# A change to a kernel

A Trainium2 kernel in raw Bass. Each change is traced through the code before it is run; then its result is given, and at the end why.

## The inputs

From the reference program:

~~~python
D_MODEL = 1024
BATCH = 1
SEQ = 256
DEPTH = 1
GRID_W = 64
CTX_LEN = 256
HEAD_DIM = 64
ROPE_THETA = 10000.0
NORM_EPS = 1e-6
Q_BLOCK = 128
DIFF_HEADS = 4
DIFF_V_DIM = 2 * HEAD_DIM
DIFF_WIDTH = DIFF_HEADS * DIFF_V_DIM
GQA_Q_HEADS = 8
GQA_KV_HEADS = 2
GQA_GROUP = GQA_Q_HEADS // GQA_KV_HEADS
GQA_WIDTH = GQA_Q_HEADS * HEAD_DIM
MIX_WIDTH = DIFF_WIDTH + GQA_WIDTH
GQA_KV_WIDTH = GQA_KV_HEADS * HEAD_DIM
IN_COLS = 3 * DIFF_WIDTH + GQA_WIDTH + 2 * GQA_KV_WIDTH
_IN_SPLITS = (DIFF_WIDTH, 2 * DIFF_WIDTH, 3 * DIFF_WIDTH,
              3 * DIFF_WIDTH + GQA_WIDTH, 3 * DIFF_WIDTH + GQA_WIDTH + GQA_KV_WIDTH)
PEER_HEADS = 8
PEER_N_KEYS = 128
PEER_N_EXPERTS = PEER_N_KEYS * PEER_N_KEYS
PEER_QUERY_DIM = 256
PEER_HALF = PEER_QUERY_DIM // 2
PEER_TOPK = 16
PEER_CHUNK = 128
DEPTH_2 = 2
MIX_WIDTH_2 = D_MODEL
FOURIER_WIDTH = MIX_WIDTH_2 // 2
N_HEADS = (MIX_WIDTH_2 - FOURIER_WIDTH) // HEAD_DIM
N_KV_HEADS = 2
KV_GROUP = N_HEADS // N_KV_HEADS
BLOCK = 128
def setup_inputs(seed=0):
    out = dict(first_inputs(seed))
    for name, value in second_inputs(seed + 1).items():
        if name != "x":
            out[name + "_2"] = value
    return out
def setup_inputs(seed=0):
    import zlib
    import numpy as np
    out = dict(_drawn_inputs(seed))
    spreads = {}
    factors = {'norm1_g': 8.0,
     'norm2_g': 8.0,
     'diff_lq1': 8.0,
     'diff_lq2': 3.224,
     'diff_subln_g': 7.713,
     'gqa_q_norm_g': 8.0,
     'gqa_k_norm_g': 8.0,
     'peer_wq': 3.511,
     'peer_subkeys': 3.488,
     'peer_u': 3.946,
     'peer_v': 3.521,
     'norm1_2': 3.694,
     'b_fourier_2': 3.774,
     'q_norm_2': 8.0,
     'k_norm_2': 8.0,
     'sink_2': 8.0,
     'g_fourier_out_2': 6.167,
     'g_attn_out_2': 5.327,
     'norm2_2': 5.524,
     'conv_b_2': 5.462}
    for name, (base, spread) in spreads.items():
        noise = np.random.default_rng([zlib.crc32(name.encode()), seed]).standard_normal(out[name].shape)
        drawn = base * np.exp(spread * noise) if base else spread * noise
        out[name] = __import__('jax').numpy.asarray(drawn.astype(out[name].dtype))
    for name, factor in factors.items():
        out[name] = (out[name] * factor).astype(out[name].dtype)
    return out
~~~

## The kernel

This version passes the check below. Parts that the changes do not touch are left out, as marked.

~~~python
from contextlib import ExitStack
import numpy as np
import concourse.bass as bass
from concourse import mybir
F32 = mybir.dt.float32
F32R = mybir.dt.float32r
U32 = mybir.dt.uint32
ALU = mybir.AluOpType
ACT = mybir.ActivationFunctionType
AX = mybir.AxisListType
P = 128
D = 1024
S = 256
NC = S // P
KD = D // P
EPS = 1e-6
HD = 64
# ... lines 18 to 23 left out
NKEY = 128
LAYERS = 2
# ... lines 26 to 31 stand in the diff
MOD_A = 4
MODA_ORDER = (0, 2, 1, 3)
# ... lines 34 to 43 left out
IP = sum(IN_PIECES)
def in_end(b):
# ... lines 46 to 55 stand in the diff
    + [(7 + UP + j, min(4, FT - 4 * j)) for j in range(DOWN)]
WO_AT = [(5 + n, 2 * half + q) for half in range(2) for n in range(2) for q in range(2)]
# ... lines 58 to 62 left out
P_O, P_UP, P_DOWN = slot_end(2), slot_end(6), slot_end(6 + UP)
assert slot_end(5) == P_O + 6
# ... lines 65 to 71 stand in the diff
STAGES = NC * PH
# ... lines 73 to 79 stand in the diff
    for name, w in widths.items():
        out[name] = (at, w)
# ... lines 82 to 89 left out
TB = 4
# ... lines 91 to 98 left out
        self.eng, self.sem, self.passed, self.base, self.n = eng, sem, passed, 0, 0
    def run(self, ins, settle=False):
        ins.then_inc(self.sem, 1)
        self.n += 1
        self.eng.wait_ge(self.sem, self.base + self.n)
        if settle:
            self.eng.sem_inc(self.passed, 1)
    def enter(self, var, per):
        self.start, self.per = self.base + self.n, per
# ... lines 108 to 111 left out
def program(nc, x, ctx, const, lpar, b1w, wq, sk, uv, lw, out):
    with ExitStack() as stack:
        def sb(name, shape, dt=F32):
            return stack.enter_context(nc.sbuf_tensor(name, shape, dt))
        def sem(name):
            return stack.enter_context(nc.semaphore(name))
        ring = sb("ring", [P, RING, SLOT])
        with nc.sbuf_tensor("arena", [P, 82 * 256], F32) as arena, nc.sbuf_tensor("hT", [P, KD, S], F32) as hT, \
                nc.sbuf_tensor("skb", [P, 2 * PH * NKEY], F32) as skb, nc.sbuf_tensor("wqb", [P, KD, 256], F32) as wqb:
            pass
        arena_r = sb("arena_r", [P, 82 * 256], F32R)
# ... lines 123 to 131 left out
        sm = sb("sm", [P, 512])
        ids = sb("ids", [P, 2, TOPK], U32)
# ... lines 134 to 139 stand in the diff
            a = of[:, kb * 256:kb * 256 + n]
            if len(shape) == 2:
                return a.rearrange("p (a b) -> p a b", a=shape[0])
            if len(shape) == 3:
                return a.rearrange("p (a b c) -> p a b c", a=shape[0], b=shape[1])
            return a
        def con(name):
            at, w = CO[name]
            return cst[:, at:at + w]
        def lpv(name):
            at, w = LO[name]
            return lp[:, at:at + w]
# ... lines 152 to 202 left out
        urow = area(8, NC, FW)
        qraw2 = area(12, NC, 512)
        kraw2 = area(16, NC, 128)
        qrow2 = area(17, NC, 512)
        krow2 = area(21, NC, 128)
        vrow2 = area(22, NC, 128)
        sqq2 = area(23, NC, 512)
# ... lines 210 to 220 stand in the diff
        hL = area(44, KD, S, of=arena_r)
        actH = area(0, FT, S, of=arena_r)
        actL = area(22, FT, S, of=arena_r)
        conv = area(52, 2, 2, S)
# ... lines 225 to 231 stand in the diff
        sil2 = small(8, 4)
        modc = small(48, 2)
# ... lines 234 to 240 left out
        rstd = small(32)
# ... lines 242 to 265 left out
        rope_t2 = [area(53, 512), area(55, 512)]
# ... lines 267 to 276 left out
        tile_done, tile_act, tile_dve = sem("tile_done"), sem("tile_act"), sem("tile_dve")
# ... lines 278 to 299 left out
        w_hi, w_lo, piece_used = sem("w_hi"), sem("w_lo"), sem("piece_used")
        stile_done, hi_out, lo_out = sem("stile_done"), sem("hi_out"), sem("lo_out")
        mix_tile, mix_hi, mix_lo = sem("mix_tile"), sem("mix_hi"), sem("mix_lo")
        act_prod, act_hi = sem("act_prod"), sem("act_hi")
        l_sc, l_masked, l_mx, l_exp, l_pt, l_pto, l_pv, l_pvo = (sem(n) for n in (
            "l_sc", "l_masked", "l_mx", "l_exp", "l_pt", "l_pto", "l_pv", "l_pvo"))
# ... lines 306 to 311 stand in the diff
            return ring[:, n % RING, :].rearrange("p (k n) -> p k n", k=KD)
        def lslot(j):
            return ring[:, (B1_SLOTS + j) % RING, :]
        def wait_slot(eng, n):
            eng.wait_ge(slot_in[n % RING], 16 * (n // RING + 1))
        def wait_lslot(eng, l, j):
            n = B1_SLOTS + j
            eng.wait_ge(slot_in[n % RING], l * (16 * LSLOTS // RING) + 16 * (n // RING + 1))
# ... lines 320 to 323 left out
        def transposes(pe, g0, tiles, off=0, base=0):
# ... lines 325 to 384 left out
        def row_tiles(rows, n=NC):
# ... lines 386 to 411 left out
        def out_high(act, *pieces):
            for p in pieces:
# ... lines 414 to 417 left out
                nc.scalar.activation(wHo[p % PIECES], out_raw(p), ACT.Copy).then_inc(wo_hi, 1)
# ... lines 419 to 424 left out
            return [[(hT[:, k, :], 0, 256, sc2[:, k:k + 1], modc[:, 24 + k, 0:1])] for k in range(KD)]
        def ops_lqk():
# ... lines 427 to 433 stand in the diff
        def weight_high(act, l, *pieces):
            for p in pieces:
                j, q = PIECE_AT[p]
                if q == 0:
                    wait_lslot(act, l, j)
                if p >= PIECES:
                    act.wait_ge(piece_used, l * PL + p - PIECES + 1)
                if P_O <= p < P_UP:
                    for kk in range(2):
                        cols_, k = slice(kk * 512, (kk + 1) * 512), 2 * q + kk
                        last = nc.scalar.activation(wH[p % PIECES][:, cols_], piece_raw(p)[:, cols_], ACT.Copy,
                                                    scale=lpv("gmix")[:, k:k + 1])
                    last.then_inc(w_hi, 1)
                    continue
                nc.scalar.activation(wH[p % PIECES], piece_raw(p), ACT.Copy).then_inc(w_hi, 1)
        def weight_rest(dve, l, *pieces):
            for p in pieces:
                dve.wait_ge(w_hi, l * PL + p + 1)
                if P_O <= p < P_UP:
                    for kk in range(2):
                        cols_, k = slice(kk * 512, (kk + 1) * 512), 2 * PIECE_AT[p][1] + kk
                        last = nc.vector.scalar_tensor_tensor(wL[p % PIECES][:, cols_], piece_raw(p)[:, cols_],
                                                              lpv("gmix")[:, k:k + 1],
                                                              wH[p % PIECES][:, cols_].bitcast(F32),
                                                              ALU.mult, ALU.subtract)
                    last.then_inc(w_lo, 1)
                    continue
                nc.vector.tensor_tensor(wL[p % PIECES], piece_raw(p), wH[p % PIECES].bitcast(F32), ALU.subtract)\
                    .then_inc(w_lo, 1)
# ... lines 463 to 471 left out
        def mix_part(dst, i):
            half, c, bank = MIX_TILES[i]
            return dst[:, 4 * half:4 * half + 4, c * P:(c + 1) * P], ps[:, bank, :].rearrange("p (k n) -> p k n", k=4)
        def mix_high(act, l, i):
            dst, src = mix_part(mixH, i)
            act.wait_ge(mix_tile, l * 4 + i + 1)
            nc.scalar.activation(dst, src, ACT.Copy).then_inc(mix_hi, 1)
        def mix_rest(dve, l, i):
            dst, src = mix_part(mixL, i)
            dve.wait_ge(mix_hi, l * 4 + i + 1)
            nc.vector.tensor_tensor(dst, src, mix_part(mixH, i)[0].bitcast(F32), ALU.subtract).then_inc(mix_lo, 1)
# ... lines 483 to 502 left out
        def heads_norm1(dve, V, run, variance, newton, rotate, cos1, sin1, rt, piece):
# ... lines 504 to 509 left out
            for raw, r0, nh, gain in ((gqraw, 0, 16, "gqn"), (gkraw, 16, 8, "gkn")):
                r3 = raw.rearrange("p c (h d) -> p (c h) d", d=HD)
# ... lines 512 to 526 left out
        def _(sp):
            head = CO["lam"][0]
            sp.dma_start(cst[:, 0:head], const[:, 0:head]).then_inc(const_in, 16)
            def b1_used(n):
                if n < MOD_A:
                    sp.wait_ge(a_raw, n + 1)
                    sp.wait_ge(a_lo, 2 * (n + 1))
                elif n in IN_SLOT:
                    sp.wait_ge(in_lo, in_end(IN_SLOT.index(n)))
                elif n in MODB_SLOT:
                    sp.wait_ge(mod_sum, KD * (MODB_SLOT.index(n) + 1))
                else:
# ... lines 539 to 552 stand in the diff
            for n in range(B1_SLOTS):
                if n >= RING:
                    b1_used(n - RING)
                w = 2048 if n == IN_SLOT[1] else SLOT
                sp.dma_start(ring[:, n % RING, 0:w], b1w[n, :, 0:w]).then_inc(slot_in[n % RING], 16)
                if n == 1:
                    sp.dma_start(ctxr, ctx.rearrange("(c p) d -> p c d", p=P)).then_inc(ctx_in, 16)
                    sp.dma_start(xr[:, :, :], x.rearrange("(c p) d -> p c d", p=P)).then_inc(x_in, 16)
                if n == MOD_A + 1:
                    sp.dma_start(cst[:, head:CW], const[:, head:CW]).then_inc(const2_in, 16)
            sp.dma_start(lps[:, :, :], lpar.rearrange("l p n -> p l n")).then_inc(lpar_in, 16)
            sp.wait_ge(modcol_done, MOD_A + MOD_B)
            sp.dma_start(wqb[:, :, :], wq[0, :, :].rearrange("p (k n) -> p k n", k=KD)).then_inc(wq_in, 16)
            sp.wait_ge(in_used, IP)
# ... lines 567 to 617 left out
        def _(pe):
# ... lines 619 to 863 left out
            with pe.Fori(0, LAYERS) as l:
# ... lines 865 to 868 left out
                def group(bank, w, lhs, rhs, n):
                    for k in range(n):
                        last = nc.tensor.matmul(ps[:, bank, 0:w], lhs(k), rhs(k), start=(k == 0), stop=(k == n - 1))
                    return last
                def split_tiles(g0, rows):
                    for k in range(KD):
                        g = g0 + k
                        if g % KD >= TB:
                            pe.wait_ge(lo_out, l * S_TILES + g - TB + 1)
                        for c in range(NC):
# ... lines 879 to 892 stand in the diff
                        if g0 is not None:
                            pe.wait_ge(lo_out, l * S_TILES + g0 + (q + 1) * kp)
                        products(p0 + q, [
# ... lines 896 to 905 left out
                for f in range(4):
# ... lines 907 to 948 stand in the diff
                def lvalues(m):
                    pe.wait_ge(l_pto, l * 8 + m + 1)
                    if m >= 1:
                        pe.wait_ge(l_pvo, l * 8 + m)
                    for g in range(2):
                        for kc in range(NC):
                            last = nc.tensor.matmul(ps[:, 4, g * HD:(g + 1) * HD],
                                                    PT2[:, m % 2, (2 * g + kc) * P:(2 * g + kc + 1) * P],
                                                    vrow2[:, kc, g * HD:(g + 1) * HD], start=(kc == 0), stop=(kc == 1))
                    last.then_inc(l_pv, 1)
                def turned(m):
                    pe.wait_ge(l_exp, l * 8 + m + 1)
                    if m >= 2:
                        pe.wait_ge(l_pto, l * 8 + m - 1)
                    for g in range(2):
                        for kc in range(NC):
                            at = (2 * g + kc) * P
                            last = nc.tensor.transpose(ps[:, 6 + m % 2, at:at + P], E2[:, m % 2, at:at + P], ident)
                    last.then_inc(l_pt, 1)
# ... lines 968 to 1019 stand in the diff
                    if ft >= 2:
                        pe.wait_ge(up_conv, l * 2 * FT + 2 * (ft - 2) + 2)
                    for t in range(2):
# ... lines 1023 to 1025 left out
                        for k in range(KD):
                            if ft == 0 and t == 0:
                                pe.wait_ge(lo_out, l * S_TILES + S_NORM2 + max(k + 1, TB + 1))
# ... lines 1029 to 1042 left out
        def _(act):
            chain = Chain(act, act_step, passed)
# ... lines 1045 to 1211 left out
            with act.Fori(0, LAYERS) as l:
# ... lines 1213 to 1223 left out
                for b in range(3):
# ... lines 1225 to 1227 left out
                    for c in range(NC):
                        src = ps[:, 4 + (2 * b + c) % 4, :]
                        if b == 0:
                            nc.scalar.activation(qraw2[:, c, :], src, ACT.Copy).then_inc(lproj_out, 1)
                        elif b == 1:
                            nc.scalar.activation(kraw2[:, c, :], src[:, 0:128], ACT.Copy)
                            nc.scalar.activation(vrow2[:, c, :], src[:, 128:256], ACT.Copy).then_inc(lproj_out, 1)
                        else:
                            nc.scalar.activation(urow[:, c, :], src, ACT.Copy).then_inc(lproj_out, 1)
                    if b == 1:
                        act.wait_ge(lproj_out, l * 6 + 4)
                        nc.scalar.activation(sqk2, kraw2, ACT.Square)
                        nc.scalar.activation(sqq2, qraw2, ACT.Square).then_inc(sq_done, 1)
                        weight_high(act, l, 8, 9)
                        roots(20, l * 4 + 7)
                        table(ACT.Exp)
# ... lines 1244 to 1251 stand in the diff
                        act.wait_ge(l_pt, l * 8 + m - 1)
                    for g in range(2):
                        nc.scalar.activation(E2[:, m % 2, g * S:(g + 1) * S], S2[:, m % 2, g * S:(g + 1) * S], ACT.Exp,
                                             bias=nmx[:, m % 2, g:g + 1], accum_out=zs[:, m % 2, g:g + 1])
# ... lines 1256 to 1284 stand in the diff
                roots(2, l * 4 + 9)
                table(ACT.Silu)
                tiles_high(act, l, S_NORM2, hH, lpv("n2"))
                weight_high(act, l, P_UP + 2)
                cv = lpv("conv").rearrange("p (f n) -> p f n", n=8)
                def gate(ft):
                    act.wait_ge(up_conv, l * 2 * FT + 2 * ft + 2)
                    if ft >= 2:
                        act.wait_ge(act_ready, l * FT + ft - 1)
                    nc.scalar.activation(sig[:, ft % 2, :], conv[:, ft % 2, 0, :], ACT.Silu).then_inc(silu_done, 1)
                def act_high(ft):
                    act.wait_ge(act_prod, l * FT + ft + 1)
                    nc.scalar.activation(actH[:, ft, :], sig[:, ft % 2, :], ACT.Copy).then_inc(act_hi, 1)
# ... lines 1298 to 1317 left out
        def _(dve):
            chain = Chain(dve, dve_step, passed)
# ... lines 1320 to 1330 left out
            def rotate(dst, src, cos, sin, nh, parts, t):
                half = HD // parts // 2
# ... lines 1333 to 1343 left out
                else:
                    s3 = src.rearrange("p (h s d) -> p h s d", s=2, d=half)
# ... lines 1346 to 1558 left out
            def products(n, c, ends=ENDS):
                for g, end in enumerate(ends):
                    start = ends[g - 1] if g else 0
                    for k in range(start, end):
                        dve.wait_ge(pair_in[k], 16 * n + 16)
                        V.tensor_tensor_reduce(out=urows[k], in0=urows[k], in1=hrow[:, c, :],
                                               scale=1.0, scalar=0.0, op0=ALU.mult, op1=ALU.add,
                                               accum_out=dots[:, c, k:k + 1]).then_inc(dots_ready, 1)
                        if k == start and g > 0:
                            weights(n, c, g - 1, ends)
                    if g == 0:
                        dve.wait_ge(prob_done, n + 1)
                        run(V.reciprocal(pz[:, c, 2:3], pz[:, c, 1:2]))
                weights(n, c, len(ends) - 1, ends)
# ... lines 1573 to 1601 left out
                run(V.scalar_tensor_tensor(xr[:, c, :], xr[:, c, :], rstd[:, c:c + 1], con("fg"), ALU.mult, ALU.mult))
            dve.wait_ge(lpar_in, 16)
            cos2 = con("cos2").rearrange("p (c d) -> p c d", c=2)
            sin2 = con("sin2").rearrange("p (c d) -> p c d", c=2)
            mask = con("mask").rearrange("p (c n) -> p c n", c=2)
            dve.sem_inc(l_x, 1)
            with dve.Fori(0, LAYERS) as l:
# ... lines 1609 to 1621 left out
                dve.wait_ge(l_par, l + 1)
# ... lines 1623 to 1641 stand in the diff
                leave(dve, ops_at(), T_BASE + L_AT, 1, off)
                leave(dve, ops_lqk(), T_BASE + L_QK, 1, off)
                def lrows(m):
                    c, j = m // 4, m % 4
                    dve.wait_ge(l_pv, l * 8 + m + 1)
                    for g in range(2):
                        last = V.tensor_scalar(mixr[:, c, 512 + (2 * j + g) * HD:512 + (2 * j + g + 1) * HD],
                                               ps[:, 4, g * HD:(g + 1) * HD], rz[:, m % 2, g:g + 1], None, ALU.mult)
                    last.then_inc(l_pvo, 1)
                def fourier_rows(c):
                    dve.wait_ge(l_yf, 2 * l + c + 1)
                    V.tensor_tensor(mixr[:, c, 0:512], ps[:, 5, :], lpv("bf"), ALU.add).then_inc(l_yfo, 1)
                sink = lpv("sink").rearrange("p (j g) -> p j g", g=2)
                def lmax(m):
                    c, j = m // 4, m % 4
                    dve.wait_ge(l_sc, l * 8 + m + 1)
# ... lines 1658 to 1664 stand in the diff
                    run(V.tensor_reduce(nmx[:, m % 2, :], s3, AX.X, ALU.max))
# ... lines 1666 to 1669 left out
                for m in range(8):
# ... lines 1671 to 1673 left out
                    run(V.tensor_tensor(rz[:, m % 2, :], zs[:, m % 2, :], zk[:, m % 2, :], ALU.add))
                    run(V.reciprocal(rz[:, m % 2, :], rz[:, m % 2, :]))
                    if m + 2 < 8:
# ... lines 1677 to 1714 stand in the diff
                tiles_rest(dve, l, S_NORM2, hL, hH, lpv("n2"))
                weight_rest(dve, l, P_UP + 2)
                cv = lpv("conv").rearrange("p (f n) -> p f n", n=8)
                def gated_value(ft):
                    dve.wait_ge(silu_done, l * FT + ft + 1)
                    V.tensor_tensor(sig[:, ft % 2, :], sig[:, ft % 2, :], conv[:, ft % 2, 1, :], ALU.mult)\
                        .then_inc(act_prod, 1)
                def act_rest(ft):
                    dve.wait_ge(act_hi, l * FT + ft + 1)
                    V.tensor_tensor(actL[:, ft, :], sig[:, ft % 2, :], actH[:, ft, :].bitcast(F32), ALU.subtract)\
                        .then_inc(act_ready, 1)
                for ft in range(FT):
                    for t in range(2):
                        dve.wait_ge(up_mid, l * 2 * FT + 2 * ft + t + 1)
# ... lines 1729 to 1751 left out
def table(n, d, theta, split):
    half = d // 2
    if split:
        freq = (np.float32(theta) ** (-np.arange(half, dtype=np.float32) / np.float32(half))).astype(np.float32)
        row, col = np.arange(n) // 64, np.arange(n) % 64
# ... lines 1757 to 1763 left out
def dft(n, scale):
# ... lines 1765 to 1767 left out
def kernel(**inp):
# ... lines 1769 to 1771 left out
    def chunks(m):
        return m.reshape(NC, P, -1).transpose(1, 0, 2).reshape(P, -1)
    def cols(vec):
        return vec.reshape(-1, P).T
    def rows(vec):
        return np.broadcast_to(vec.reshape(1, -1), (P, vec.size))
    def ktiles(w):
        return w.reshape(-1, P, w.shape[1]).transpose(1, 0, 2).reshape(P, -1)
# ... lines 1780 to 1788 left out
    cos1, sin1 = table(S, HD // 2, 10000.0, True)
    cos2, sin2 = table(S, HD, 10000.0, False)
    q, k = np.arange(S)[:, None], np.arange(S)[None, :]
    mask = np.where(np.abs(q - k) <= 128, 0.0, NEG).astype(np.float32)
    cs, sn = dft(S, S ** -0.5)
    cd, sd = dft(FW, FW ** -0.5)
    const = dict(
# ... lines 1796 to 1799 left out
        lam=rows(np.concatenate([a[n][0] for n in ("diff_lq1", "diff_lq2", "diff_lk1", "diff_lk2")])),
# ... lines 1801 to 1809 stand in the diff
    wout = np.concatenate([wout[0:512], swap_heads(wout[512:1024], 0)], axis=0)
    mods = [ktiles(wmod[:, i * 512:(i + 1) * 512]) for i in range(MODS)]
    early = {IN_SLOT[i]: ktiles(parts[n]) for i, n in enumerate(("dk", "kv", "gq", "dq", "dv"))}
# ... lines 1813 to 1818 left out
    for l in range(LAYERS):
        w2 = a["w_in_2"][l]
        wo = a["w_o_2"][l]
# ... lines 1822 to 1829 stand in the diff
                                     (j * 256 + i * P, FF + j * 256 + i * P)], axis=1))
        s += [ktiles(down[j * 512:(j + 1) * 512]) for j in range(DOWN)]
        lw.append(np.stack([slot_of(m) for m in s]))
# ... lines 1833 to 1848 left out
~~~

## The check

Each version is built for the chip and then run in the instruction-level simulator with its race detector on. The run must end, and the outputs must be finite and agree with the reference within bounds. A version can fail by a data race, a semaphore race, a deadlock, NaN or inf, wrong values, a read of memory that it has not written, or a refusal by the build. The simulator fills memory that was never written with NaN and refuses most reads of bytes that still belong to an earlier tile. The race detector takes semaphore waits and drains, with what follows from them, as order. Queue order serves between TensorE's matmuls and transposes, except in the row-tile case below; on another engine it does not order a compute instruction's write after an earlier compute instruction's read, whatever the distance. It also counts as data races, when nothing orders them, two engines on one PSUM bank and 32-partition quadrant, reads included; two matmuls from different row tiles of one tiling mode into one bank and quadrant; and two Pool instructions in which different Q7 cores both read or both write the same 16 partitions, the cores being counted from each operand's start partition. A wait on an engine's compute instruction covers its earlier compute instructions. Most reads of SBUF or PSUM bytes last written under another tensor's name are refused, padding included.

## Change 1, to the kernel above

~~~diff
--- before.py
+++ after.py
@@ -26,6 +26,8 @@
 FF = 2816
 FT = FF // P
 FW = 512
+HALF_S = S // 2 + 1
+DFT = 2 * HALF_S
 NEG = -3.0e38
 RING = 4
 SLOT = 4096
@@ -46,10 +48,10 @@
     return sum(IN_PIECES[:b + 1])
 UP = FF // 256
 DOWN = (FT + 3) // 4
-LAYER_STEPS = 75 + 2 * FT
+LAYER_STEPS = 79 + 2 * FT
 LSLOTS = 3 + 1 + 1 + 2 + UP + DOWN
 assert LSLOTS % RING == 0
-HALF_SLOTS = (1, 4, LSLOTS - 1)
+SLOT_WIDTH = {1: 2048, 3: 2048 + P, 4: 2048, LSLOTS - 1: 2048}
 PIECE = 1024
 PIECES = 3
 SPLIT = [(0, 4), (1, 2), (2, 4), (5, 4), (6, 4)] + [(7 + j, 4) for j in range(UP)] \
@@ -65,7 +67,9 @@
 assert PL % PIECES == 0
 S_NORM1, S_NORM2 = 0, 8
 S_TILES = 16
-MIX_TILES = ((0, 0, 0), (0, 1, 5), (1, 0, 2), (1, 1, 5))
+MIX_TILES = ((0, 0, 5), (0, 1, 3), (1, 0, 5), (1, 1, 5))
+MIX_BANK = ((2, 0), (6, 4))
+SCORE_BANK = (0, 2, 0, 2, 0, 2, 0, 0)
 NS = 16
 GROUP = 4
 GROUPS = TOPK // GROUP
@@ -73,7 +77,7 @@
 ENDS = tuple(GROUP * (g + 1) for g in range(GROUPS))
 LAST_ENDS = (4, 8, 12, 14, 15, 16)
 CONST = dict(ident=128, c2=16, bmod=48, n1g=8, n2g=8, subg=1, sum4=2, lam=256, gqn=64, gkn=64,
-             cos1=128, sin1=128, cos2=128, sin2=128, iota=16, mask=512, dfts=1024, fg=1024)
+             cos1=128, sin1=128, cos2=128, sin2=128, iota=16, mask=512, dfts=2 * DFT, fg=1024, fsym=3)
 LPAR = dict(n1=8, n2=8, qn=64, kn=64, sink=8, gmix=8, bf=512, conv=FT * 8)
 def offsets(widths):
     out, at = {}, 0
@@ -134,6 +138,7 @@
         pos = sb("pos", [P, 2, TOPK], U32)
         sidx = sb("sidx", [P, 2, TOPK], U32)
         wk = sb("wk", [P, 2 * P])
+        rot = sb("rot", [P, 4, NC * HD])
         ps = stack.enter_context(nc.psum_tensor("ps", [P, 8, 512], F32))
         def area(kb, *shape, of=arena):
             n = int(np.prod(shape))
@@ -210,11 +215,11 @@
         sqk2 = area(27, NC, 128)
         qT2 = area(28, 4, S)
         kT2 = area(32, 1, S)
-        AT = area(33, 4, 512)
+        AT = area(33, 4, DFT)
         yT = area(41, 4, S)
         mixr = area(45, NC, 1024)
-        mixH = area(28, KD, S, of=arena_r)
-        mixL = area(36, KD, S, of=arena_r)
+        mixH = area(33, KD, S, of=arena_r)
+        mixL = area(12, KD, S, of=arena_r)
         S2 = area(0, 2, 512)
         E2 = area(4, 2, 512)
         PT2 = area(8, 2, 512)
@@ -225,7 +230,7 @@
         sig = area(56, 2, S)
         wH = [area(58 + 8 * i, PIECE, of=arena_r) for i in range(PIECES)]
         wL = [area(62 + 8 * i, PIECE, of=arena_r) for i in range(PIECES)]
-        junk_l = area(12, 512)
+        junk_l = area(23, 512)
         junk_v = area(32, D)
         junk = area(28, D)
         silu = small(8, 2)
@@ -306,6 +311,7 @@
         yt_done, yt_out = sem("yt_done"), sem("yt_out")
         l_yf, l_yfo, l_fo, l_oo, l_x = (sem(n) for n in ("l_yf", "l_yfo", "l_fo", "l_oo", "l_x"))
         up_mid, up_conv, silu_done, act_ready = (sem(n) for n in ("up_mid", "up_conv", "silu_done", "act_ready"))
+        l_wf = sem("l_wf")
         dn_out, l_par, out_done = sem("dn_out"), sem("l_par"), sem("out_done")
         block = stack.enter_context(nc.Block())
         def slot(n):
@@ -427,7 +433,7 @@
             return ([[(kT2[:, 0, :], 0, 256, None, None), (qT2[:, 0, :], 256, 512, None, None)]]
                     + [[(qT2[:, k, :], 0, 256, None, None)] for k in range(1, 4)])
         def ops_at():
-            return [[(AT[:, k, :], 0, 512, None, None)] for k in range(4)]
+            return [[(AT[:, k, :], 0, DFT, None, None)] for k in range(4)]
         def piece_raw(p):
             j, q = PIECE_AT[p]
             return lslot(j)[:, q * PIECE:(q + 1) * PIECE]
@@ -539,14 +545,14 @@
                     sp.wait_ge(wo_lo, 4 * (n - OUT_AT + 1))
             def l_used(l, j):
                 if j == 3:
-                    sp.wait_ge(yt_done, l * 4 + 4)
+                    sp.wait_ge(yt_done, l * 2 + 2)
                 elif j == 4:
                     sp.wait_ge(l_yf, l * 2 + 2)
                 else:
                     sp.wait_ge(w_lo, l * PL + slot_end(j))
             def load_layer(l, j):
                 n = B1_SLOTS + j
-                w = 2048 if j in HALF_SLOTS else SLOT
+                w = SLOT_WIDTH.get(j, SLOT)
                 src = lw[l, j, :, 0:w] if isinstance(l, int) else \
                     lw[bass.ds(l, 1), j, :, 0:w].rearrange("a p n -> (a p) n")
                 sp.dma_start(ring[:, n % RING, 0:w], src).then_inc(slot_in[n % RING], 16)
@@ -879,14 +885,15 @@
                             last = nc.tensor.matmul(ps[:, k % TB, c * P:(c + 1) * P], rows[:, c, k * P:(k + 1) * P],
                                                     scale_diag[:, c, :], start=True, stop=True)
                         last.then_inc(stile_done, 1)
-                def products(p, triples):
+                def products(p, triples, close=True):
                     pe.wait_ge(w_lo, l * PL + p + 1)
                     for dst, ah, al, cols_, first, end in triples:
                         nc.tensor.matmul(dst, ah, wH[p % PIECES][:, cols_], start=first, stop=False, skip_group_check=True)
                         nc.tensor.matmul(dst, ah, wL[p % PIECES][:, cols_], start=False, stop=False, skip_group_check=True)
                         last = nc.tensor.matmul(dst, al, wH[p % PIECES][:, cols_], start=False, stop=end,
                                                 skip_group_check=True)
-                    last.then_inc(piece_used, 1)
+                    if close:
+                        last.then_inc(piece_used, 1)
                 def rows_by(p0, w, banks, high, rest, g0=None):
                     kp = PIECE // w
                     for q in range(KD // kp):
@@ -907,42 +914,48 @@
                     g = T_BASE + L_AT + f
                     tile_free(pe, g, off)
                     for c in range(NC):
-                        last = nc.tensor.matmul(ps[:, g % TB, :], urow[:, c, f * P:(f + 1) * P],
-                                                con("dfts")[:, c * 512:(c + 1) * 512], start=(c == 0), stop=(c == 1))
+                        last = nc.tensor.matmul(ps[:, g % TB, 0:DFT], urow[:, c, f * P:(f + 1) * P],
+                                                con("dfts")[:, c * DFT:(c + 1) * DFT], start=(c == 0), stop=(c == 1))
                     last.then_inc(tile_done, 1)
+                def fourier(f):
+                    if f < 2:
+                        if f == 0:
+                            wait_lslot(pe, l, 3)
+                        else:
+                            pe.wait_ge(yt_out, l * 2 + 1)
+                        tables = lslot(3)
+                        waves = tables[:, f * 1024:(f + 1) * 1024].rearrange("p (k n) -> p k n", k=4)
+                        for i in range(2):
+                            part = ps[:, 5, i * HALF_S:(i + 1) * HALF_S]
+                            middle = f == 1 and i == 0
+                            for k in range(4 if middle else 0):
+                                nc.tensor.matmul(part, tables[:, 2048:2048 + P], AT[:, k, 0:HALF_S], start=(k == 0),
+                                                 stop=False, skip_group_check=True)
+                            for k in range(4):
+                                last = nc.tensor.matmul(part, waves[:, k, i * P:(i + 1) * P],
+                                                        AT[:, k, f * HALF_S:(f + 1) * HALF_S],
+                                                        start=(k == 0 and not middle), stop=(k == 3), skip_group_check=True)
+                        last.then_inc(yt_done, 1)
+                        return
+                    c = f - 2
+                    pe.wait_ge(yt_out, l * 2 + 2)
+                    pe.wait_ge(l_wf, 4 * l + 4)
+                    folded = lslot(4)[:, 2048:4096].rearrange("p (k n) -> p k n", k=4)
+                    if c == 1:
+                        pe.wait_ge(l_yfo, 2 * l + 1)
+                    group(5, 512, lambda k: yT[:, k, c * P:(c + 1) * P], lambda k: folded[:, k, :], 4).then_inc(l_yf, 1)
                 pe.wait_ge(l_qk, l + 1)
                 transposes(pe, T_BASE + L_QK, [[krow2[:, c, :] for c in range(NC)]
                                                + [qrow2[:, c, 0:P] for c in range(NC)]]
                            + [[qrow2[:, c, k * P:(k + 1) * P] for c in range(NC)] for k in range(1, 4)], off)
+                fourier(0)
                 drained(L_QK + 4)
-                def fourier(f):
-                    if f < 4:
-                        if f == 0:
-                            wait_lslot(pe, l, 3)
-                        else:
-                            pe.wait_ge(yt_out, l * 4 + f)
-                        dft = lslot(3).rearrange("p (t k n) -> p t k n", t=2, k=4)
-                        for t in range(2):
-                            for k in range(4):
-                                last = nc.tensor.matmul(ps[:, 5, 0:S], dft[:, t, k, f * P:(f + 1) * P],
-                                                        AT[:, k, t * S:(t + 1) * S], start=(t == 0 and k == 0),
-                                                        stop=(t == 1 and k == 3))
-                        last.then_inc(yt_done, 1)
-                        return
-                    c = f - 4
-                    pe.wait_ge(yt_out, l * 4 + 4)
-                    if c == 0:
-                        wait_lslot(pe, l, 4)
-                    else:
-                        pe.wait_ge(l_yfo, 2 * l + 1)
-                    wf = lslot(4)[:, 0:2048].rearrange("p (k n) -> p k n", k=4)
-                    group(5, 512, lambda k: yT[:, k, c * P:(c + 1) * P], lambda k: wf[:, k, :], 4).then_inc(l_yf, 1)
                 def lscores(m):
                     c, j = m // 4, m % 4
                     if m >= 2:
-                        pe.wait_ge(l_masked, l * 8 + m - 1)
+                        pe.wait_ge(l_masked, l * 8 + m - (0 if m == 7 else 1))
                     for g in range(2):
-                        last = nc.tensor.matmul(ps[:, 2 * (m % 2) + g, 0:S],
+                        last = nc.tensor.matmul(ps[:, SCORE_BANK[m] + g, 0:S],
                                                 qT2[g * HD:(g + 1) * HD, j, c * P:(c + 1) * P],
                                                 kT2[g * HD:(g + 1) * HD, 0, :], start=True, stop=True)
                     last.then_inc(l_sc, 1)
@@ -968,52 +981,55 @@
                 def mix_tiles(i):
                     half, c, bank = MIX_TILES[i]
                     if half == 0:
-                        pe.wait_ge(l_yfo, 2 * l + c + 1)
-                        pe.wait_ge(l_masked, l * 8 + 7)
+                        pe.wait_ge(l_yfo, 2 * l + 2)
+                        if c == 1:
+                            pe.wait_ge(l_masked, l * 8 + 6)
                     else:
                         pe.wait_ge(l_pvo, l * 8 + 4 * c + 4)
-                        pe.wait_ge(l_masked, l * 8 + 8)
-                        if c == 1:
-                            pe.wait_ge(mix_lo, l * 4 + 2)
+                        pe.wait_ge(mix_lo, l * 4 + (3 if c == 1 else 1))
                     for k in range(4):
                         at = half * 512 + k * P
                         last = nc.tensor.transpose(ps[:, bank, k * P:(k + 1) * P], mixr[:, c, at:at + P], ident)
                     last.then_inc(mix_tile, 1)
-                def mix_products(i):
+                def mix_products(i, chunks=range(NC)):
                     half, n, q = i // 4, (i // 2) % 2, i % 2
-                    bank = (0, 2, 6, 4)[2 * half + n]
+                    bank = MIX_BANK[half][n]
                     products(P_O + i, [
                         (ps[:, bank + c, :], mixH[:, 4 * half + 2 * q + kk, c * P:(c + 1) * P],
                          mixL[:, 4 * half + 2 * q + kk, c * P:(c + 1) * P], slice(kk * 512, (kk + 1) * 512),
-                         q + kk == 0, q + kk == 2) for c in range(NC) for kk in range(2)])
+                         q + kk == 0, q + kk == 2) for c in chunks for kk in range(2)], chunks[-1] == NC - 1)
                 lscores(0)
                 lscores(1)
-                for m in range(6):
-                    lscores(m + 2)
-                    if m < 5:
-                        fourier(m)
+                for m in range(8):
+                    if m + 2 < 8:
+                        lscores(m + 2)
+                    if m < 3:
+                        fourier(m + 1)
+                    elif m == 3:
+                        mix_tiles(0)
+                    elif m == 4:
+                        mix_tiles(1)
+                        for c in range(NC):
+                            pe.wait_ge(mix_lo, l * 4 + c + 1)
+                            mix_products(0, (c,))
+                    else:
+                        if m == 6:
+                            pe.wait_ge(l_masked, l * 8 + 8)
+                            mix_tiles(2)
+                        mix_products(m - 4)
                     turned(m)
                     if m >= 1:
                         lvalues(m - 1)
-                fourier(5)
-                mix_tiles(0)
-                turned(6)
-                lvalues(5)
-                mix_tiles(1)
-                turned(7)
-                lvalues(6)
-                mix_tiles(2)
-                pe.wait_ge(mix_lo, l * 4 + 2)
-                mix_products(0)
                 lvalues(7)
-                mix_products(1)
                 pe.wait_ge(mix_lo, l * 4 + 3)
+                mix_products(4, (0,))
                 mix_tiles(3)
-                mix_products(2)
-                mix_products(3)
+                mix_products(5, (0,))
                 pe.wait_ge(mix_lo, l * 4 + 4)
-                for i in range(4, 8):
-                    mix_products(i)
+                mix_products(4, (1,))
+                mix_products(5, (1,))
+                mix_products(6)
+                mix_products(7)
                 pe.wait_ge(l_rows, 2 * l + 2)
                 split_tiles(S_NORM2, xr)
                 for ft in range(FT):
@@ -1244,8 +1260,21 @@
                 def mix_square(c, half):
                     return nc.scalar.activation(junk_l, mixr[:, c, half * 512:(half + 1) * 512], ACT.Square,
                                                 accum_out=ss[:, 2 * c + half:2 * c + half + 1])
+                def waves_out(f):
+                    act.wait_ge(yt_done, l * 2 + f + 1)
+                    src = ps[:, 5, 0:DFT].rearrange("p (t n) -> p t n", t=2)
+                    nc.scalar.activation(yT[:, 2 * f:2 * f + 2, 0:P], src[:, :, 0:P], ACT.Copy)
+                    if f == 0:
+                        last = nc.scalar.activation(yT[:, 0:2, P:S], src[:, :, P:0:-1], ACT.Copy)
+                    else:
+                        nc.scalar.activation(yT[:, 2, P:S], src[:, 0, P:0:-1], ACT.Copy, scale=con("fsym")[:, 2:3])
+                        last = nc.scalar.activation(yT[:, 3, P:S], src[:, 1, P:0:-1], ACT.Copy, scale=-1.0)
+                    last.then_inc(yt_out, 1)
+                weight_high(act, l, P_O, P_O + 1)
                 leave(act, ops_at(), T_BASE + L_AT, 0, off)
                 leave(act, ops_lqk(), T_BASE + L_QK, 0, off)
+                waves_out(0)
+                weight_high(act, l, P_O + 2)
                 for m in range(8):
                     act.wait_ge(l_mx, l * 8 + m + 1)
                     if m >= 2:
@@ -1256,29 +1285,30 @@
                         last = nc.scalar.activation(zk[:, m % 2, g:g + 1], lpv("sink")[:, 2 * (m % 4) + g:2 * (m % 4) + g + 1],
                                                     ACT.Exp, bias=nmx[:, m % 2, g:g + 1])
                     last.then_inc(l_exp, 1)
-                    if m < 4:
-                        act.wait_ge(yt_done, l * 4 + m + 1)
-                        nc.scalar.activation(yT[:, m, :], ps[:, 5, 0:S], ACT.Copy).then_inc(yt_out, 1)
-                    if m < 3:
-                        weight_high(act, l, P_O + m)
+                    if m == 0:
+                        waves_out(1)
+                    if m == 4:
+                        mix_high(act, l, 1)
                     act.wait_ge(l_pt, l * 8 + m + 1)
                     if m >= 2:
                         act.wait_ge(l_pv, l * 8 + m - 1)
                     nc.scalar.activation(PT2[:, m % 2, :], ps[:, 6 + m % 2, :], ACT.Copy).then_inc(l_pto, 1)
-                    if m >= 6:
-                        mix_high(act, l, m - 6)
-                mix_high(act, l, 2)
-                chain.run(mix_square(0, 0))
+                    if m == 3:
+                        mix_high(act, l, 0)
+                    if m == 4:
+                        chain.run(mix_square(0, 0))
+                        chain.run(mix_square(1, 0))
+                    if m >= 5:
+                        weight_high(act, l, P_O + m - 2)
+                    if m == 6:
+                        mix_high(act, l, 2)
                 chain.run(mix_square(0, 1))
-                weight_high(act, l, P_O + 3)
                 mix_high(act, l, 3)
-                weight_high(act, l, P_O + 4)
-                chain.run(mix_square(1, 0))
                 mix_square(1, 1).then_inc(sq_done, 1)
                 table(ACT.Sqrt)
-                weight_high(act, l, P_O + 5)
+                weight_high(act, l, P_O + 6)
                 roots(4, l * 4 + 8)
-                weight_high(act, l, *range(P_O + 6, P_UP + 2))
+                weight_high(act, l, *range(P_O + 7, P_UP + 2))
                 act.wait_ge(l_oo, 4 * l + 3)
                 squares(xr, ss, 0, 1)
                 act.sem_inc(sq_done, 1)
@@ -1623,19 +1653,43 @@
                 weight_rest(dve, l, 0)
                 tiles_rest(dve, l, S_NORM1, hL, hH, lpv("n1"))
                 weight_rest(dve, l, *range(1, P_O - 2))
+                def rotation(i, gain):
+                    run(V.tensor_tensor(rot[:, 2 * i, :].rearrange("p (c d) -> p c d", c=NC), cos2,
+                                        gain.unsqueeze(1).broadcast_to([P, NC, HD]), ALU.mult))
+                    halves = rot[:, 2 * i + 1, :].rearrange("p (c s d) -> p c s d", c=NC, s=2)
+                    sines = sin2.rearrange("p c (s d) -> p c s d", s=2)
+                    for s in range(2):
+                        other = gain[:, (1 - s) * HD // 2:(2 - s) * HD // 2]
+                        run(V.tensor_tensor(halves[:, :, s, :], sines[:, :, s, :],
+                                            other.unsqueeze(1).broadcast_to([P, NC, HD // 2]), ALU.mult))
+                def fold_fourier():
+                    wait_lslot(dve, l, 4)
+                    raw, folded = lslot(4)[:, 0:2048], lslot(4)[:, 2048:4096]
+                    for t in range(2):
+                        near, far = raw[:, t * 512:(t + 1) * 512], raw[:, 1024 + t * 512:1024 + (t + 1) * 512]
+                        plus, minus = folded[:, t * 512:(t + 1) * 512], folded[:, 1024 + t * 512:1024 + (t + 1) * 512]
+                        if t == 0:
+                            V.scalar_tensor_tensor(plus, far, con("fsym")[:, 0:1], near, ALU.mult, ALU.add).then_inc(l_wf, 1)
+                            V.scalar_tensor_tensor(minus, near, con("fsym")[:, 1:2], far, ALU.mult, ALU.add).then_inc(l_wf, 1)
+                        else:
+                            V.tensor_tensor(plus, near, far, ALU.add).then_inc(l_wf, 1)
+                            V.tensor_tensor(minus, far, near, ALU.subtract).then_inc(l_wf, 1)
+                rotation(0, lpv("qn"))
+                rotation(1, lpv("kn"))
+                fold_fourier()
                 dve.wait_ge(sq_done, l * 4 + 7)
                 run(V.tensor_reduce(ss[:, 0:16], sqq2.rearrange("p c (h d) -> p (c h) d", d=HD), AX.X, ALU.add))
                 run(V.tensor_reduce(ss[:, 16:20], sqk2.rearrange("p c (h d) -> p (c h) d", d=HD), AX.X, ALU.add))
                 variance(20, HD)
                 weight_rest(dve, l, P_O - 2, P_O - 1)
                 newton(20, l * 4 + 7)
-                for raw, r0, nh, gain in ((qraw2, 0, 16, "qn"), (kraw2, 16, 4, "kn")):
+                for raw, r0, nh in ((qraw2, 0, 16), (kraw2, 16, 4)):
                     r3 = raw.rearrange("p c (h d) -> p (c h) d", d=HD)
                     run(V.tensor_tensor(r3, r3, rstd[:, r0:r0 + nh].unsqueeze(2).broadcast_to([P, nh, HD]), ALU.mult))
-                    run(V.tensor_tensor(r3, r3, lpv(gain).unsqueeze(1).broadcast_to([P, nh, HD]), ALU.mult))
                 for c in range(NC):
-                    run(rotate(krow2[:, c, :], kraw2[:, c, :], cos2[:, c, :], sin2[:, c, :], 2, 1, rope_t2))
-                    last = rotate(qrow2[:, c, :], qraw2[:, c, :], cos2[:, c, :], sin2[:, c, :], 8, 1, rope_t2)
+                    own = slice(c * HD, (c + 1) * HD)
+                    run(rotate(krow2[:, c, :], kraw2[:, c, :], rot[:, 2, own], rot[:, 3, own], 2, 1, rope_t2))
+                    last = rotate(qrow2[:, c, :], qraw2[:, c, :], rot[:, 0, own], rot[:, 1, own], 8, 1, rope_t2)
                     if c == 0:
                         run(last)
                 last.then_inc(l_qk, 1)
@@ -1658,7 +1712,7 @@
                     if m >= 2:
                         dve.wait_ge(l_exp, l * 8 + m - 1)
                     s3 = S2[:, m % 2, :].rearrange("p (g n) -> p g n", g=2)
-                    V.scalar_tensor_tensor(s3, ps[:, 2 * (m % 2):2 * (m % 2) + 2, 0:S], HD ** -0.5,
+                    V.scalar_tensor_tensor(s3, ps[:, SCORE_BANK[m]:SCORE_BANK[m] + 2, 0:S], HD ** -0.5,
                                            mask[:, c, :].unsqueeze(1).broadcast_to([P, 2, S]), ALU.mult, ALU.add)\
                         .then_inc(l_masked, 1)
                     dve.wait_ge(l_masked, l * 8 + m + 1)
@@ -1677,38 +1731,39 @@
                         lmax(m + 2)
                     if m < 3:
                         weight_rest(dve, l, P_O + m)
+                    if m == 4:
+                        mix_rest(dve, l, 1)
                     if m >= 1:
                         lrows(m - 1)
-                    if m == 5:
+                    if m == 1:
                         fourier_rows(0)
+                    if m == 2:
+                        fourier_rows(1)
+                    if m == 3:
+                        mix_rest(dve, l, 0)
+                    if m >= 5:
+                        weight_rest(dve, l, P_O + m - 2)
                     if m == 6:
-                        fourier_rows(1)
-                        mix_rest(dve, l, 0)
-                    if m == 7:
-                        mix_rest(dve, l, 1)
                         mix_rest(dve, l, 2)
                 lrows(7)
-                weight_rest(dve, l, P_O + 3)
                 mix_rest(dve, l, 3)
-                weight_rest(dve, l, P_O + 4)
                 dve.wait_ge(sq_done, l * 4 + 8)
                 variance(4, FW)
-                weight_rest(dve, l, P_O + 5)
+                weight_rest(dve, l, P_O + 6)
                 newton(4, l * 4 + 8)
-                def mixed(half, n, bank):
+                def mixed(half, n):
                     dve.wait_ge(piece_used, l * PL + P_O + 4 * half + 2 * n + 2)
                     for c in range(NC):
                         dst, j = xr[:, c, n * 512:(n + 1) * 512], 2 * c + half
-                        V.scalar_tensor_tensor(dst, ps[:, bank + c, :], rstd[:, j:j + 1], dst, ALU.mult, ALU.add)\
+                        V.scalar_tensor_tensor(dst, ps[:, MIX_BANK[half][n] + c, :], rstd[:, j:j + 1], dst, ALU.mult, ALU.add)\
                             .then_inc(l_oo if half else l_fo, 1)
-                mixed(0, 0, 0)
-                weight_rest(dve, l, P_O + 6)
-                mixed(0, 1, 2)
+                mixed(0, 0)
                 weight_rest(dve, l, P_O + 7)
+                mixed(0, 1)
                 dve.wait_ge(l_fo, 4 * l + 4)
-                mixed(1, 0, 6)
+                mixed(1, 0)
                 weight_rest(dve, l, P_UP)
-                mixed(1, 1, 4)
+                mixed(1, 1)
                 weight_rest(dve, l, P_UP + 1)
                 dve.wait_ge(l_oo, 4 * l + 4)
                 normed(9)
@@ -1801,9 +1856,10 @@
         gqn=rows(a["gqa_q_norm_g"][0]), gkn=rows(a["gqa_k_norm_g"][0]),
         cos1=chunks(cos1), sin1=chunks(sin1), cos2=chunks(cos2), sin2=chunks(sin2),
         iota=rows(np.arange(16, dtype=np.float32)), mask=chunks(mask),
-        dfts=chunks(np.concatenate([cs, sn], axis=1)), fg=rows(a["final_norm_g"]),
+        dfts=chunks(np.concatenate([cs[:, 0:HALF_S], sn[:, 0:HALF_S]], axis=1)), fg=rows(a["final_norm_g"]),
+        fsym=np.stack([np.arange(P) > 0, -1.0 * (np.arange(P) > 0), np.where(np.arange(P) > 0, -1.0, 1.0)], axis=1),
         sum4=np.tile(np.eye(2, dtype=np.float32), (P // 2, 1)))
-    const = np.ascontiguousarray(np.concatenate([const[n] for n in CONST], axis=1))
+    const = np.ascontiguousarray(np.concatenate([const[n] for n in CONST], axis=1).astype(np.float32))
     win, wout, wmod = a["w_in"][0], a["w_out"][0], a["w_mod"][0]
     parts = dict(dq=win[:, 0:512], dk=win[:, 512:1024], dv=win[:, 1024:1536],
                  gq=swap_heads(win[:, 1536:2048], 1), kv=win[:, 2048:2304])
@@ -1822,8 +1878,12 @@
         wo = np.concatenate([wo[0:FW], swap_heads(wo[FW:], 0)], axis=0)
         up, down = a["w_up_2"][l], a["w_down_2"][l]
         s = [ktiles(swap_heads(w2[:, FW:FW + 512], 1)), ktiles(w2[:, FW + 512:]), ktiles(w2[:, 0:FW])]
-        s.append(np.concatenate([ktiles(cd), ktiles(-sd)], axis=1))
-        s.append(ktiles(a["w_fourier_2"][l]))
+        half = FW // 2
+        middle = np.concatenate([cd[0:P, half:half + 1], np.zeros((P, P - 1), np.float32)], axis=1)
+        s.append(np.concatenate([ktiles(cd[:, 0:half]), ktiles(sd[:, 0:half]), middle], axis=1))
+        wf = a["w_fourier_2"][l]
+        far = np.concatenate([wf[half:half + 1], wf[:half:-1]], axis=0)
+        s.append(np.concatenate([ktiles(wf[0:half]), ktiles(far)], axis=1))
         s += [ktiles(wo[:, i * 512:(i + 1) * 512]) for i in range(2)]
         for j in range(UP):
             s.append(np.concatenate([ktiles(up[:, at:at + P]) for i in range(2) for at in
~~~

### Trace

1. Hunks in order.
   - Constants: HALF_S=129, DFT=258, LAYER_STEPS +4, SLOT_WIDTH, MIX_TILES banks 5,3,5,5, MIX_BANK, SCORE_BANK, `dfts` 516 columns, `fsym` 3.
   - SBUF: `rot`; AT 33..37.03; mixH 33..41; mixL 12..20; junk_l 23..25 (arena units of 256 words).
   - New semaphore `l_wf`; yt_done is now 2 per layer.
   - SP: slot 3 is released at yt_done 2l+2, and its width is 2176.
   - PE: `close` flag, folded `fourier`, new interleaving of scores, mix tiles and products.
   - ACT: `waves_out`, moved mix_high, mix_square and weight_high.
   - DVE: `rotation`, `fold_fourier`, moved rests and rows, `mixed` by MIX_BANK.
   - Host: half DFT tables, `middle`, near and far halves.

2. LAYER_STEPS. `rotation` has 1+2 `run` calls and is called twice, so +6. The two gain `run` calls go, so -2. The net is +4, which is 75 to 79. ACT keeps three `chain.run` calls. Both agree.

3. Space. `rot` adds 512 words; cst goes from 1024 to 516+3, which is -505. Growth is 28 bytes and the full total cannot be formed from the printed lines.

4. Fourier values. With P = cos·cos and M = sin·sin, y[f]=P-M and y[512-f]=P+M. The sum is P(W[f]+W[512-f]) + M(W[512-f]-W[f]).
   - `far` has row 0 = wf[256] and row i = wf[512-i], because `wf[:half:-1]` runs 511..257.
   - Is row 0 right? `plus` is far*0+near = W[0]. `minus` is near*0+far = W[256], so M row 0 must hold P[256].
   - The sine column 0 gives zero, and `middle` adds cd[:,256] in column 0. It holds only 128 rows and serves all four k; (-1)^d has period 2, so all k agree.
   - The mirror `P:0:-1` gives indices 128..1 for s=128..255, which is 256-s. M is negated, and `fsym[:,2]` is +1 at partition 0. The values close.

5. Layouts. waves f is `tables[:, f*1024:...]` as k=4, n=256, and part i is frequencies 128i.., so yT[2f+i]. folded k is plus0, plus1, minus0, minus1, the same order. 2048+128=2176 equals SLOT_WIDTH[3]. Bank 5 uses 258 of 512 words. A `start` on the second part clears written-bits, not data, as the Trainium skill's PSUM page says; part 0 is already finished.

6. Slot 4's upper half: who writes it first? DVE does, under `ring`, after `wait_lslot(dve, l, 4)`. That DMA followed w_lo of slot 0, so old readers are done. PE waits `l_wf, 4*l+4`; SP waits l_yf 2l+2 before refilling. DVE's reads of near and far precede l_wf, so they are covered too. The slot 4 load needs w_lo 4, and weight_rest 0..7 is queued before the fold, so no cycle forms.

7. Is AT complete when `fourier(0)` runs before `drained`? The four QK transposes reuse the four tile banks of AT; the freeing waits lie in left-out helpers, but each bank overwrite needs its AT tile evacuated, so the four tiles cover AT. Bank 5 last held urow c=1, which PE has already consumed from SBUF.

8. `rot` is written by waiting `run` calls before rotate. Cos is times gain[d]; sine half s is times gain of the other half, which matches src[other]*sin[d]. The body of `rotate` is largely left out, so its indexing of sin is not visible. fsym and cos2 come with the constants that PE and DVE already use.

9. Overlays.
   - mixH over AT: the first mix_high is at m=3; the last AT reader, fourier(1), precedes yt_out 2, l_yf, l_yfo and mix_tile.
   - qT2 (28..32) and kT2 (32) stay clear of mixH until lscores(7).
   - mixL covers qraw2, kraw2 and part of qrow2, all read before the QK evacuation that DVE waits on.
   - junk_v 32..36 meets mixH, and junk_l lies on sqq2. junk_v's uses are left out; sqq2's reads end before l_qk, which reaches ACT through the QK tiles.

10. Scores. m=2..6 each wait l_masked m-1, the previous user of their banks (6 follows 4 in bank 0). m=7 also uses bank 0 and waits l_masked 7, that is score 6. DVE's lmax(6) is in trip 4, PE's lscores(7) in trip 5: no cycle. g=0 always lands in an even bank and g=1 in an odd one, so the row tiles do not share a bank.

11. First trips. At m=0, fourier(1) waits yt_out 1 from ACT's waves_out(0); ACT then does exp(0) and waves_out(1), and PE's turned(0) comes after fourier(1). At m=1, fourier(2) waits yt_out 2, then lvalues(0); DVE runs lrows(0), fourier_rows(0). At m=2, fourier(3) waits l_yfo 2l+1, available from DVE's trip 1.

12. Middle trips.
   - m=3: mix_tiles(0) in bank 5 waits l_yfo 2, given by DVE at m=2.
   - m=4: mix_tiles(1) in bank 3 waits l_masked 6, from lmax(5) in DVE's trip 3. ACT does mix_high(1) right after exp(4). DVE does lmax(6), whose lscores(6) PE has issued, then mix_rest(1). Could PE's wait on mix_lo 2 before turned(4) be circular? Neither ACT nor DVE needs turned(4) or lvalues(3) before that point, so it is not.
   - Product 0 writes bank 2, free after l_masked 6, and bank 3 after mix_lo 2.

13. Last trips.
   - m=5: ACT's weight_high(P_O+3) needs piece_used P_O+1, closed at m=4.
   - m=6: PE waits l_masked 8, so banks 0,1 are free for product 2. mix_tiles(2) in bank 5 waits mix_lo 1 and l_pvo 4.
   - m=7: product 3 needs weight_rest(P_O+3) from DVE's trip 5.
   - Afterwards lvalues(7) waits l_pto 8, freeing banks 6,7 for products 4,5. mix_tiles(3) waits mix_lo 3 and l_pvo 8, which also frees bank 4. mix_lo 4 frees bank 5 for products 6,7.
   - `close` fires once per piece, on the c=1 call, in the order P_O+4, P_O+5.

14. ACT squares at m=4 read Fourier columns of both chunks; mix_high(0) waited mix_tile 1, behind which PE waited l_yfo 2. (0,1) follows mix_tile 3, behind l_pvo 4. `mixed` reads banks 2, 0, 6, 4 after piece_used P_O+2, +4, +6, +8, matching the pieces.

15. Legality. ACT.Copy with a [P,1] scale already appears in weight_high; all PSUM readers are ACT or DVE. A step of -1 is an ordinary element step, though the Trainium skill does not say how the builder takes the slice.

16. Forecast: no fault is found. The riskiest new access is product 0 into bank 3 while mix tile 1 is being evacuated; `pe.wait_ge(mix_lo, l * 4 + c + 1)` with c=1 closes it. What remains open is the left-out body of rotate. The version should pass.

Verdict before the run: it passes the check (chance of passing: 80 in 100).

### Result

The version passed the check. It also gave the right result on a Trainium2 chip.

## Why change 1 passed

A near version failed with a data race:

~~~text
PsumBankConflict: PSUM bank conflict (core 0): PE WRITE(ps) and the earlier PE WRITE(ps) both use PSUM bank 0, partitions 0-31, and nothing orders them: the earlier instruction is PE instruction #1811 and engine PE is only synchronized with PE instructions through #1802. PSUM collision: two Tensor Engine matmuls from different row tiles (stationary operands at SBUF partitions 0 and 64, tiling mode 64x128) write the same PSUM bank quadrant (partitions 0-127 and 0-127) without ordering. The PE array runs different row tiles of one tiling mode concurrently; on trn2 this is NRT error 1004 (PSUM_COLLISION) at 4 or more fp32 columns per matmul and silently wrong sums at 1-2 columns.
[cut]
~~~

From that version to this one (the hunks that bear on the fault; 8 others are left out):

~~~diff
--- before.py
+++ after.py
@@ -70,4 +70,5 @@
 MIX_TILES = ((0, 0, 5), (0, 1, 3), (1, 0, 5), (1, 1, 5))
 MIX_BANK = ((2, 0), (6, 4))
+SCORE_BANK = (0, 2, 0, 2, 0, 2, 0, 0)
 NS = 16
 GROUP = 4
@@ -951,7 +954,7 @@
                     c, j = m // 4, m % 4
                     if m >= 2:
-                        pe.wait_ge(l_masked, l * 8 + m - 1)
+                        pe.wait_ge(l_masked, l * 8 + m - (0 if m == 7 else 1))
                     for g in range(2):
-                        last = nc.tensor.matmul(ps[:, m % 2, g * S:(g + 1) * S],
+                        last = nc.tensor.matmul(ps[:, SCORE_BANK[m] + g, 0:S],
                                                 qT2[g * HD:(g + 1) * HD, j, c * P:(c + 1) * P],
                                                 kT2[g * HD:(g + 1) * HD, 0, :], start=True, stop=True)
@@ -1704,5 +1713,5 @@
                         dve.wait_ge(l_exp, l * 8 + m - 1)
                     s3 = S2[:, m % 2, :].rearrange("p (g n) -> p g n", g=2)
-                    V.scalar_tensor_tensor(s3, ps[:, m % 2, :].rearrange("p (g n) -> p g n", g=2), HD ** -0.5,
+                    V.scalar_tensor_tensor(s3, ps[:, SCORE_BANK[m]:SCORE_BANK[m] + 2, 0:S], HD ** -0.5,
                                            mask[:, c, :].unsqueeze(1).broadcast_to([P, 2, S]), ALU.mult, ALU.add)\
                         .then_inc(l_masked, 1)
~~~

The easiest place to break is `lscores`. Its two matmuls per head pair contract over `qT2[g * HD:(g + 1) * HD, ...]`, so g=0 starts at SBUF partition 0 and g=1 at 64. These are different row tiles with no wait between them.

The rule comes from the check's text, the message, and the PSUM page of the Trainium skill: two row tiles of one tiling mode may not write one bank and quadrant unordered, and TensorE queue order does not serve there.

Here `ps[:, SCORE_BANK[m] + g, 0:S]` with `SCORE_BANK = (0, 2, 0, 2, 0, 2, 0, 0)` puts g=0 in bank 0 or 2 and g=1 in bank 1 or 3. `lmax` reads the same pair. Score 7 reuses banks 0 and 1 after score 6, so `(0 if m == 7 else 1)` makes it wait for l_masked 7.

The near version wrote `ps[:, m % 2, g * S:(g + 1) * S]`, so both row tiles hit one bank, at disjoint columns. Its message names bank 0, row tiles at 0 and 64, mode 64x128. Even m gives bank 0, so the pair is likely the g=0 and g=1 matmuls of one `lscores` call. The earlier kernel's `2 * (m % 2) + g` also separated them.

Spreading the scores again takes banks 2 and 3, so the wait for l_masked 6 before mix tile 1 covers bank 3 for that tile and bank 2 for product 0; the `mix_lo` waits before product 0 are for the mix tiles, not for the scores.

The trace in hindsight. Step 10 decided it: even bank for g=0, odd for g=1, and l_masked 7 before score 7. Step 16 named bank 3 under product 0 as the riskiest access; that access is new and its wait holds, but the near run shows the row-tile split was the sharper edge, which the trace gave one sentence. Steps 7, 8 and 9 rested partly on left-out lines (the tile helpers, the body of `rotate`, the uses of junk_v). The pass settles those doubts for this check, and also step 15's doubt about the `P:0:-1` slices, which the build took. The chip run agrees on the result.

To carry over. When PSUM banks of matmuls that contract over partition halves are reassigned, check that the row tiles starting at partitions 0 and 64 land in different banks; disjoint columns of one bank and TensorE queue order do not separate them.
